# A change to a kernel

A Trainium2 kernel in raw Bass. Each change is traced through the code before it is run; then its result is given, and at the end why.

## The inputs

From the reference program:

~~~python
D_MODEL = 1024
BATCH = 1
SEQ = 1024
DEPTH = 1
N_HEADS = 8
HEAD_DIM = 64
ATTN_WIDTH = N_HEADS * HEAD_DIM
CONV_CH = D_MODEL - ATTN_WIDTH
IN_COLS = 2 * CONV_CH + 3 * ATTN_WIDTH
CONV_WIDTH = 31
ROT_DIM = HEAD_DIM // 4
ROPE_THETA = 500000.0
DILATED_PATTERNS = ((128, 1), (512, 4), (2048, 16))
N_EXPERTS = 32
TOP_K = 4
D_FF = D_MODEL
SWIGLU_LIMIT = 7.0
SWIGLU_ALPHA = 1.702
MOE_BLOCK = 128
NORM_EPS = 1e-6
kernel_name = "hybrid_conv_dilated_attn_moe_adaln"
F32 = jnp.float32
_drawn_inputs = setup_inputs
def setup_inputs(seed: int = 0) -> dict:
    key = jax.random.key(seed)
    ks = jax.random.split(key, 24)
    def nrm(k, shape, scale):
        return jax.random.normal(k, shape, F32) * scale
    x = nrm(ks[0], (BATCH, SEQ, D_MODEL), 1.0)
    c = nrm(ks[1], (BATCH, D_MODEL), 1.0)
    positions = (jax.random.randint(ks[2], (BATCH, 1), 0, 4096, dtype=jnp.int32)
                 + jnp.arange(SEQ, dtype=jnp.int32)[None, :])
    return {
        "x": x,
        "c": c,
        "positions": positions,
        "w_ada": nrm(ks[3], (DEPTH, D_MODEL, 6 * D_MODEL), 0.5 * D_MODEL ** -0.5),
        "b_ada": nrm(ks[4], (DEPTH, 6 * D_MODEL), 0.02),
        "g_mix": 1.0 + nrm(ks[5], (DEPTH, D_MODEL), 0.05),
        "w_in": nrm(ks[6], (DEPTH, D_MODEL, IN_COLS), D_MODEL ** -0.5),
        "conv_w": nrm(ks[7], (DEPTH, CONV_WIDTH, 1, CONV_CH), CONV_WIDTH ** -0.5),
        "conv_b": nrm(ks[8], (DEPTH, CONV_CH), 0.02),
        "conv_ln_g": 1.0 + nrm(ks[9], (DEPTH, CONV_CH), 0.05),
        "conv_ln_b": nrm(ks[10], (DEPTH, CONV_CH), 0.02),
        "w_out": nrm(ks[11], (DEPTH, D_MODEL, D_MODEL), D_MODEL ** -0.5),
        "g_ffn": 1.0 + nrm(ks[12], (DEPTH, D_MODEL), 0.05),
        "w_router": nrm(ks[13], (DEPTH, D_MODEL, N_EXPERTS), D_MODEL ** -0.5),
        "b_router": nrm(ks[14], (DEPTH, N_EXPERTS), 0.01),
        "w_gu": nrm(ks[15], (DEPTH, N_EXPERTS, D_MODEL, 2 * D_FF), D_MODEL ** -0.5),
        "b_gu": nrm(ks[16], (DEPTH, N_EXPERTS, 2 * D_FF), 0.02),
        "w_down": nrm(ks[17], (DEPTH, N_EXPERTS, D_FF, D_MODEL), D_FF ** -0.5),
        "b_down": nrm(ks[18], (DEPTH, N_EXPERTS, D_MODEL), 0.02),
        "g_final": 1.0 + nrm(ks[19], (D_MODEL,), 0.05),
    }
def setup_inputs(seed=0):
    import zlib
    import numpy as np
    out = dict(_drawn_inputs(seed))
    spreads = {}
    factors = {'g_mix': 3.934,
     'conv_b': 6.215,
     'conv_ln_g': 4.508,
     'conv_ln_b': 21.65,
     'b_router': 13.891,
     'b_gu': 8.0,
     'b_down': 24.442,
     'g_ffn': 2.859}
    for name, (base, spread) in spreads.items():
        noise = np.random.default_rng([zlib.crc32(name.encode()), seed]).standard_normal(out[name].shape)
        drawn = base * np.exp(spread * noise) if base else spread * noise
        out[name] = __import__('jax').numpy.asarray(drawn.astype(out[name].dtype))
    for name, factor in factors.items():
        out[name] = (out[name] * factor).astype(out[name].dtype)
    return out
~~~

## The kernel

This version passes the check below. Parts that the changes do not touch are left out, as marked.

~~~python
import math
from contextlib import ExitStack
import numpy as np
import concourse.bass as bass
from concourse import mybir
F32 = mybir.dt.float32
BF16 = mybir.dt.bfloat16
I32 = mybir.dt.int32
U32 = mybir.dt.uint32
ALU = mybir.AluOpType
ACT = mybir.ActivationFunctionType
AX_X = mybir.AxisListType.X
P = 128
T = 1024
TT = T // P
D = 1024
KD = D // P
HALF = 512
CH = 512
CT = CH // P
TAPS = 31
PADDED = T + TAPS - 1
HEADS = 8
HD = 64
ROT = 16
THETA = 500000.0
QT = HEADS * HD // P
NE = 32
TOPK = 4
LIMIT = 7.0
ALPHA = 1.702
EPS = 1e-6
PIECE = 256
SLOTS = 256
WIDTHS = tuple(range(64, SLOTS + 1, 32))
CLASSES = len(WIDTHS)
MORE = 16
VISITS = NE + MORE
NEVER = 8192.0
RING = 12
RING1 = 8
BIG = 1e30
FT = D // P
LINKS_PER_VISIT = 7
ROUND = 12582912.0
TWO_PI_A = 6.28125
TWO_PI_B = float(np.float32(round((2 * math.pi - 6.28125) * 2**20) / 2**20))
TWO_PI_C = float(2 * math.pi - TWO_PI_A - TWO_PI_B)
class Chain:
    def __init__(self, engine, sem):
        self.engine, self.sem, self.count, self.base = engine, sem, 0, 0
    def loop(self, turn, per):
        self.start, self.per = self.count, per
        self.base = turn * per
    def end(self, times):
        assert self.count - self.start == self.per, (self.count - self.start, self.per)
        self.base = (times - 1) * self.per
    def mark(self, ins):
        self.count += 1
        ins.then_inc(self.sem, 1)
    def wait(self):
        self.engine.wait_ge(self.sem, self.base + self.count)
    def __call__(self, ins):
        self.mark(ins)
        self.wait()
def decoder_layer(nc, x, c, positions, w_ada, b_ada, g_mix, w_in, conv_w, conv_b, conv_ln_g, conv_ln_b,
                  w_out, g_ffn, w_router, b_router, w_gu, b_gu, w_down, b_down, g_final, out):
    ctx = ExitStack()
    with ctx:
        def sb(name, shape, dt=F32):
            return ctx.enter_context(nc.sbuf_tensor(name, shape, dt))
        def sem(name):
            return ctx.enter_context(nc.semaphore(name))
        xn_rows = nc.dram_tensor("xn_rows", (T, D), F32).ap()
        sum_rows = nc.dram_tensor("sum_rows", (T + SLOTS, D), F32).ap()
        ring = sb("ring", [P, RING, KD, PIECE])
        high = ring[:, RING1:RING].rearrange("p s k n -> p (s k n)")
        qT = high[:, 0:QT * T].rearrange("p (f t) -> p f t", f=QT)
        kT = high[:, QT * T:2 * QT * T].rearrange("p (f t) -> p f t", f=QT)
        at_h = 0
        at_u = at_h + KD * T
        at_y = at_u + CT * PADDED
        at_v = at_y + CT * T
        at_trig = at_v + TT * HALF
        at_mask = at_trig + 2 * T
        arena = sb("arena", [P, at_mask + T])
        def part(start, size, **dims):
            view = arena[:, start:start + size]
            if dims:
                (name, n), = dims.items()
                view = view.rearrange(f"p ({name} n) -> p {name} n", **{name: n})
            return view
# ... lines 93 to 113 left out
        h2T = [part(at_v + i * D, D, k=KD) for i in range(2)]
        acc_sb = [part(at_v + 2 * D + i * D, D) for i in range(2)]
        square = part(at_trig, D)
        b_down_sb = arena[0:NE, at_trig + D:at_trig + 2 * D]
        gate2_b = part(at_u + 2 * D, D)
        g_cols = part(at_u + 3 * D, TT * NE * 4).bitcast(BF16).rearrange("p (t e n) -> p t e n", t=TT, e=NE)
        gates = part(at_mask, TT * NE, t=TT)
        place = part(at_mask + TT * NE, TT * NE, t=TT)
        g_rest = part(at_mask + 2 * TT * NE, TT * NE, t=TT)
        is_before = part(at_y, MORE * NE, o=MORE)
        more_before = part(at_y + MORE * NE, MORE * NE, o=MORE)
        xT = part(at_v, KD * SLOTS, k=KD)
        got = [part(at_v + 2 * D + b * D, D) for b in range(2)]
        actT = part(at_y, FT * SLOTS, k=FT)
        yT = part(at_y + FT * SLOTS, KD * SLOTS, k=KD)
        y_nat = [part(at_h + b * D, D) for b in range(2)]
        onehot = part(at_h + 2 * D, TT * SLOTS // 2).bitcast(BF16).rearrange("p (t n) -> p t n", t=TT)
        g_buf, u_buf, s_buf, t_buf = (part(at_h + 3 * D + i * 2 * SLOTS, 2 * SLOTS, k=2) for i in range(4))
        fin = part(at_u, 4 * D, t=4)
        fin_square = part(at_y, D)
        g_fin_b = part(at_v, D)
# ... lines 135 to 140 left out
        C_ADA, C_MIX, C_FFN, C_CB, C_LG, C_LB = 8, 56, 64, 72, 76, 80
        conv_cols = sb("conv_cols", [P, TAPS * CT])
        bgu = sb("bgu", [P, NE, 2 * FT])
# ... lines 144 to 182 left out
        bias_e = sb("bias_e", [P, 2 * FT])
# ... lines 184 to 186 left out
        look = sb("look", [P, 2, 2])
        here = sb("here", [P, 2, 2])
# ... lines 189 to 195 left out
        v_int = sb("v_int", [P, 2, VISITS + 1], I32)
        o_tmp = sb("o_tmp", [P, 4, MORE])
        n_vis = sb("n_vis", [P, 1], I32)
        bank = [ctx.enter_context(nc.psum_tensor(f"bank{i}", [P, HALF], F32)) for i in range(4)]
        wide = [ctx.enter_context(nc.psum_tensor(f"wide{i}", [P, 2 * HALF], F32)) for i in range(2)]
        def half(i):
            return bank[i][:, :] if i < 4 else wide[(i - 4) // 2][:, (i % 2) * HALF:(i % 2 + 1) * HALF]
        list_ps = half(7)[:, 0:16].rearrange("p (b n) -> p b n", b=2)
        names = """small_loaded consts_made idents_made iotas_made chain_pool chain_dve
# ... lines 205 to 209 left out
            gate2_loaded b_down_loaded mixed mix_read x1_made ssq2_made rstd2_made xn_made xn_turned h2_low h2_high
            logits_summed top_made exp4_made picked_made gatesT_made bd_summed bd_read acc_made
            placed counted settles tables_ready zeros_made
            list_made list_summed gather_ready gathered_a gathered_b x2_turned x2_made
            pair_summed g_made pair_read t_made s_made act_made y_summed y_copied y_turned y_made
            scattered_a scattered_b g_final_loaded fin_ssq fin_rstd fin_made""".split()
        S = {n: sem(n) for n in names}
        dense_loaded = [sem(f"dense_loaded{i}") for i in range(RING1)]
        x_loaded = [sem(f"x_loaded{t}") for t in range(TT)]
        x_back = [sem(f"x_back{b}") for b in range(2)]
        xn_stored = [sem(f"xn_stored{b}") for b in range(2)]
        acc_stored = [sem(f"acc_stored{b}") for b in range(2)]
        fin_loaded = [sem(f"fin_loaded{b}") for b in range(4)]
        fin_stored = [sem(f"fin_stored{b}") for b in range(4)]
        piece_loaded = [sem(f"piece_loaded{i}") for i in range(RING)]
        def columns(w, first):
            return w[:, first:first + PIECE].rearrange("(k p) n -> p k n", p=P)
        def rows(v, n=P):
            return v.rearrange("(q p) -> q p", p=n)
        dense = [(columns(w_ada, i * PIECE), "mod_summed", i + 1) for i in range(8)]
        AG = len(dense)
        dense += [(columns(w_in, first), "ag_summed", used)
                  for first, used in ((0, 7), (CH, 8), (PIECE, 15), (CH + PIECE, 16))]
        QK = len(dense)
# ... lines 234 to 237 left out
        dense += [(columns(w_ada, (20 + i) * PIECE), "gates_summed", 5 + i) for i in range(4)]
        OUT = len(dense)
        dense += [(columns(w_out, i * PIECE), "mixed", TT) for i in range(4)]
        def dense_piece(n):
            return ring[:, n % RING1]
        def ring_slot(i):
            return (i + 6) % RING
        block = ctx.enter_context(nc.Block())
        @block.sync
        def _(sp):
            for t in range(TT):
                sp.dma_start(x_in[:, t, :], x[t * P:(t + 1) * P, :]).then_inc(x_loaded[t], 16)
            for n, (src, _, _) in enumerate(dense):
                if n >= RING1:
                    sp.wait_ge(S[dense[n - RING1][1]], dense[n - RING1][2])
                sp.dma_start(dense_piece(n), src).then_inc(dense_loaded[n % RING1], 16)
            def expert_piece(e, i):
                w, first = (w_gu, (i // 2) * PIECE + (i % 2) * D) if i < 8 else (w_down, (i - 8) * PIECE)
                return w[bass.ds(e, 1), :, first:first + PIECE].rearrange("a (k p) n -> p (a k) n", p=P)
            for i in range(RING):
                slot = ring_slot(i)
                if slot < RING1:
                    last = max(n for n in range(len(dense)) if n % RING1 == slot)
                    sp.wait_ge(S[dense[last][1]], dense[last][2])
                else:
                    sp.wait_ge(S["scored"], TT * HEADS)
                sp.dma_start(ring[:, slot], expert_piece(0, i)).then_inc(piece_loaded[i], 16)
            sp.wait_ge(S["tables_ready"], 1)
            with sp.Fori(1, VISITS) as v:
                cls = sp.value_load(v_int[0:1, 1, bass.ds(v, 1)], min_val=0, max_val=CLASSES)
                with sp.If(cls > 0):
                    e = sp.value_load(v_int[0:1, 0, bass.ds(v, 1)], min_val=0, max_val=NE - 1)
                    for i in range(RING):
                        if i < 8:
                            sp.wait_ge(S["pair_summed"], v * FT + (2 * (i // 2 + 1) - FT))
                        else:
                            sp.wait_ge(S["y_summed"], v * KD + (2 * (i - 7) - KD))
                        sp.dma_start(ring[:, ring_slot(i)], expert_piece(e, i)).then_inc(piece_loaded[i], 16)
            for t in range(TT):
                sp.wait_ge(S["fin_made"], t + 1)
                sp.dma_start(out[t * P:(t + 1) * P, :], fin[:, t % 4, :]).then_inc(fin_stored[t % 4], 16)
            for b in range(4):
                sp.wait_ge(fin_stored[b], 16 * TT // 4)
        @block.gpsimd
        def _(pool):
            link = Chain(pool, S["chain_pool"])
            G = nc.gpsimd
            def diagonal(m, view, value, base, pattern):
                link(G.affine_select(out=view, in_=view, compare_op=ALU.not_equal, fill=value, base=base, pattern=pattern,
                                     channel_multiplier=1))
# ... lines 288 to 313 left out
            def rsqrt_mean(t, sums, mean, result, ready, done):
                pool.wait_ge(S[ready], t + 1)
                link(G.tensor_scalar(mean[:, t:t + 1], sums[:, t:t + 1], 1.0 / D, EPS, ALU.mult, ALU.add))
                G.tensor_tensor(result[:, t:t + 1], mean[:, t:t + 1], minus_half[:, :], ALU.pow).then_inc(S[done], 1)
            for t in range(TT):
                rsqrt_mean(t, ssq, mean_sq, rstd, "ssq_made", "rstd_made")
            def reload(t):
                pool.dma_start(x_again[:, t % 2, :], x[t * P:(t + 1) * P, :]).then_inc(x_back[t % 2], 16)
# ... lines 322 to 354 left out
            def settle(before=None):
                if before is not None:
                    pool.wait_ge(S["settles"], before)
                G.tensor_tensor(settled[:, :], minus_half[0:1, :], minus_half[0:1, :], ALU.add).then_inc(S["settles"], 1)
            def gather(n, before=None):
                pool.wait_ge(S["gather_ready"], n + 1)
                settle(before)
                for b, done in enumerate(("gathered_a", "gathered_b")):
                    pool.indirect_dma_start(got[b], None, xn_rows, bass.IndirectOffsetOnAxis(ap=gather_i[:, b:b + 1], axis=0),
                                            bounds_check=T - 1, oob_is_err=False).then_inc(S[done], 16)
            def scatter(n):
                for b, done in enumerate(("scattered_a", "scattered_b")):
                    pool.wait_ge(S["y_made"], n * 4 + (2 * b + 2))
                    settle(n * 3 + (b + 1))
                    pool.indirect_dma_start(sum_rows, bass.IndirectOffsetOnAxis(ap=scatter_i[:, b:b + 1], axis=0), y_nat[b], None,
                                            bounds_check=T + SLOTS - 1, oob_is_err=True, compute_op=ALU.add).then_inc(S[done], 16)
            gather(0)
            with pool.Fori(0, VISITS) as v:
                cls = pool.value_load(v_int[0:1, 1, bass.ds(v, 1)], min_val=0, max_val=CLASSES)
                with pool.If(cls > 0):
                    scatter(v)
                    gather(v + 1, v * 3 + 3)
            n = pool.value_load(n_vis[0:1, 0:1], min_val=NE, max_val=VISITS)
            scatter(n)
            pool.wait_ge(S["scattered_a"], n * 16 + 32)
            settle(n * 3 + 3)
            pool.wait_ge(S["scattered_b"], n * 16 + 32)
# ... lines 382 to 391 left out
        def _(act):
            A = nc.scalar
# ... lines 394 to 453 left out
            def copy_attn(qt):
                act.wait_ge(S["attn_turned"], qt + 1)
                A.copy(attnT[:, :, qt * P:(qt + 1) * P], half(3).rearrange("p (f t) -> p f t", f=QT)).then_inc(S["attn_made"], 1)
            ITEMS = TT * HEADS
# ... lines 458 to 484 left out
            def turn_x(n):
                for k in range(KD):
                    if k % 2 == 0:
                        act.wait_ge(S["x2_turned"], n * 4 + (k // 2 + 1))
                    ins = A.activation(xT[:, k, :], wide[0][:, (k % 4) * SLOTS:(k % 4 + 1) * SLOTS], ACT.Identity,
                                       scale=scale2[:, k:k + 1], bias=mod2[:, k:k + 1])
                    if k % 2:
                        ins.then_inc(S["x2_made"], 1)
            act.wait_ge(S["tables_ready"], 1)
            for m in range(2):
                A.copy(yT[:, m, 0:1], yT[:, m, 1:2]).then_inc(S["y_copied"], 1)
            turn_x(0)
            with act.Fori(0, VISITS) as v:
                cls = act.value_load(v_int[0:1, 1, bass.ds(v, 1)], min_val=0, max_val=CLASSES)
                with act.If(cls > 0):
                    for j in range(FT):
                        act.wait_ge(S["g_made"], v * FT + (j + 1))
                        A.activation(s_buf[:, j % 2, :], g_buf[:, j % 2, :], ACT.Sigmoid, scale=ALPHA).then_inc(S["s_made"], 1)
                    turn_x(v + 1)
                    for m in range(KD):
                        act.wait_ge(S["y_summed"], v * KD + (m + 1))
                        A.copy(yT[:, m, :], half(6 + m % 2)[:, 0:SLOTS]).then_inc(S["y_copied"], 1)
            for t in range(TT):
                act.wait_ge(fin_loaded[t % 4], 16 * (t // 4 + 1))
                if t >= 1:
# ... lines 510 to 512 left out
        def _(dve):
            link = Chain(dve, S["chain_dve"])
            V = nc.vector
# ... lines 516 to 640 left out
            ITEMS = TT * HEADS
# ... lines 642 to 759 left out
            link(V.tensor_copy(g_cols[:, :, :, 5], g_rest))
            for b in range(2):
                dve.wait_ge(acc_stored[b], 16 * TT // 2)
            for buf in (got[0], got[1], part(at_y, 4 * D)):
                V.memset(buf, 0.0)
            V.tensor_copy(here[:, 0, :], slot_id[:, :])
            link(V.memset(wide[1][:, :], 0.0))
            for ps in bank:
                V.memset(ps[:, :], 0.0).then_inc(S["pair_read"], 1)
            dve.wait_ge(S["pair_read"], 4)
            V.memset(o_tmp[:, 3, :], 0.0).then_inc(S["tables_ready"], 1)
            def write_list(n):
                e = dve.value_load(v_int[0:1, 0, bass.ds(n, 1)], min_val=0, max_val=NE - 1)
                V.tensor_copy(g_e[:, :, :], g_cols[:, :, bass.ds(e, 1), :].rearrange("p t a n -> p t (a n)"))
                link(V.tensor_scalar(place_e[:, :], place[:, :, bass.ds(e, 1)].rearrange("p t a -> p (t a)"),
                                     v_tab[:, 2, bass.ds(n, 1)], None, ALU.subtract))
                for t in range(TT):
                    ins = V.tensor_scalar(onehot[:, t, :], iota_b[:, :], place_e[:, t:t + 1], None, ALU.is_equal)
                ins.then_inc(S["list_made"], 1)
            def read_list(n):
                dve.wait_ge(S["list_summed"], n + 1)
                link(V.tensor_copy(list_sb[:, :, :], list_ps))
                V.tensor_tensor(look[:, 0, :], list_sb[:, :, 0], list_sb[:, :, 1], ALU.add)
                V.tensor_tensor(list_sb[:, :, 6], slot_id[:, :], list_sb[:, :, 2], ALU.mult)
                link(V.tensor_tensor(look[:, 1, :], list_sb[:, :, 3], list_sb[:, :, 4], ALU.add))
                V.tensor_tensor(list_sb[:, :, 7], slot_id[:, :], list_sb[:, :, 6], ALU.subtract)
                link(V.tensor_tensor(look[:, 1, :], look[:, 1, :], list_sb[:, :, 5], ALU.add))
                link(V.tensor_tensor(look[:, 0, :], look[:, 0, :], list_sb[:, :, 7], ALU.add))
                V.tensor_copy(gather_i[:, :], look[:, 0, :]).then_inc(S["gather_ready"], 1)
            def shift_lists(v):
                dve.wait_ge(S["scattered_a"], v * 16 + 16)
                dve.wait_ge(S["scattered_b"], v * 16 + 16)
                V.tensor_copy(scatter_i[:, :], here[:, 0, :])
                link(V.tensor_copy(gone_g[:, :], here[:, 1, :]))
            def y_out(n):
                for i in range(4):
                    b, h = i // 2, i % 2
                    dve.wait_ge(S["y_turned"], n * 4 + (i + 1))
                    hs = slice(h * HALF, (h + 1) * HALF)
                    V.scalar_tensor_tensor(out=y_nat[b][:, hs], in0=half(4 + h), scalar=gone_g[:, b:b + 1], in1=gate2_b[:, hs],
                                           op0=ALU.mult, op1=ALU.mult).then_inc(S["y_made"], 1)
            def finish_pair(v, j):
                dve.wait_ge(S["s_made"], v * FT + (j + 1))
                dve.wait_ge(S["t_made"], v * FT + (j + 1))
                V.tensor_tensor(actT[:, j, :], t_buf[:, j % 2, :], s_buf[:, j % 2, :], ALU.mult).then_inc(S["act_made"], 1)
            write_list(0)
            read_list(0)
            with dve.Fori(0, VISITS) as v:
                cls = dve.value_load(v_int[0:1, 1, bass.ds(v, 1)], min_val=0, max_val=CLASSES)
                with dve.If(cls > 0):
                    link.loop(v, LINKS_PER_VISIT)
                    e = dve.value_load(v_int[0:1, 0, bass.ds(v, 1)], min_val=0, max_val=NE - 1)
                    shift_lists(v)
                    V.tensor_copy(here[:, :, :], look[:, :, :])
                    link(V.tensor_copy(bias_e[:, :], bgu[:, bass.ds(e, 1), :].rearrange("p a j -> p (a j)")))
                    write_list(v + 1)
                    for j in range(FT):
                        if j == 2:
                            y_out(v)
                        if j == 4:
                            read_list(v + 1)
                        ps = bank[j % 4]
                        dve.wait_ge(S["pair_summed"], v * FT + (j + 1))
                        V.tensor_scalar(g_buf[:, j % 2, :], ps[:, 0:SLOTS], bias_e[:, j:j + 1], LIMIT, ALU.add,
                                        ALU.min).then_inc(S["g_made"], 1)
                        V.tensor_scalar(u_buf[:, j % 2, :], ps[:, SLOTS:2 * SLOTS], bias_e[:, FT + j:FT + j + 1], LIMIT + 1,
                                        ALU.add, ALU.min).then_inc(S["pair_read"], 1)
                        if j >= 1:
                            finish_pair(v, j - 1)
                        dve.wait_ge(S["pair_read"], v * FT + (j + 5))
                        V.scalar_tensor_tensor(out=t_buf[:, j % 2, :], in0=u_buf[:, j % 2, :], scalar=1.0 - LIMIT, in1=g_buf[:, j % 2, :],
                                               op0=ALU.max, op1=ALU.mult).then_inc(S["t_made"], 1)
                    finish_pair(v, FT - 1)
            n = dve.value_load(n_vis[0:1, 0:1], min_val=NE, max_val=VISITS)
            link.end(n)
            shift_lists(n)
# ... lines 836 to 842 left out
        def _(pe):
            M = nc.tensor
            def piece(n):
                pe.wait_ge(dense_loaded[n % RING1], 16 * (n // RING1 + 1))
                return dense_piece(n)
            def product(ps, pairs):
                pairs = list(pairs)
                for i, (w, m) in enumerate(pairs):
                    ins = M.matmul(ps, w, m, start=i == 0, stop=i == len(pairs) - 1)
                return ins
# ... lines 853 to 867 left out
            def mod_rows(first):
                for i in range(4):
                    w = piece(first + i)
                    product(wide[0][:, i * PIECE:(i + 1) * PIECE], ((c_bc[:, k, :], w[:, k, :]) for k in range(KD))).then_inc(S["gates_summed"], 1)
# ... lines 872 to 930 left out
            ITEMS = TT * HEADS
# ... lines 932 to 1019 left out
            def make_list(n):
                pe.wait_ge(S["list_made"], n + 1)
                for b in range(2):
                    ins = product(list_ps[:, b, :], ((onehot[:, t, b * P:(b + 1) * P], g_e[:, t, :]) for t in range(TT)))
                ins.then_inc(S["list_summed"], 1)
            def turn_x(n, first):
                pe.wait_ge(S["gathered_a"], n * 16 + 16)
                pe.wait_ge(S["gathered_b"], n * 16 + 16)
                for q in range(4):
                    if q >= 2:
                        pe.wait_ge(S["x2_made"], n * 4 + (q - 1))
                    elif not first:
                        pe.wait_ge(S["y_made"], n * 4 + (q - 1))
                    for k in (2 * q, 2 * q + 1):
                        for b in range(2):
                            at = (k % 4) * SLOTS + b * P
                            ins = M.transpose(wide[0][:, at:at + P], got[b][:, k * P:(k + 1) * P], ident[:, :])
                    ins.then_inc(S["x2_turned"], 1)
            def turn_y(n):
                pe.wait_ge(S["y_copied"], n * KD + 2)
                pe.wait_ge(S["x2_made"], n * 4 + 4)
                for i in range(4):
                    b, h = i // 2, i % 2
                    if i >= 2:
                        pe.wait_ge(S["y_made"], n * 4 + (i - 1))
                    for m in range(4):
                        ins = M.transpose(half(4 + h)[:, m * P:(m + 1) * P], yT[:, 4 * h + m, b * P:(b + 1) * P], ident[:, :])
                    ins.then_inc(S["y_turned"], 1)
            def visit(v, n):
                for j in range(FT):
                    if j == 0:
                        pe.wait_ge(S["x2_made"], v * 4 + 4)
                    if j == 2:
                        turn_y(v)
                    if j == 4:
                        make_list(v + 1)
                    if j % 2 == 0:
                        pe.wait_ge(piece_loaded[j], v * 16 + 16)
                        pe.wait_ge(piece_loaded[j + 1], v * 16 + 16)
                    pe.wait_ge(S["pair_read"], v * FT + (j + 1))
                    for half_p in range(2):
                        w = ring[:, ring_slot(2 * (j // 2) + half_p)]
                        ins = product(bank[j % 4][:, half_p * SLOTS:half_p * SLOTS + n],
                                      ((w[:, k, (j % 2) * P:(j % 2 + 1) * P], xT[:, k, 0:n]) for k in range(KD)))
                    ins.then_inc(S["pair_summed"], 1)
                turn_x(v + 1, False)
                pe.wait_ge(S["act_made"], v * FT + FT)
                for m in range(KD):
                    if m % 2 == 0:
                        pe.wait_ge(piece_loaded[8 + m // 2], v * 16 + 16)
                    pe.wait_ge(S["y_copied"], v * KD + (m + 1))
                    if m == 1:
                        pe.wait_ge(S["gather_ready"], v + 2)
                    w = ring[:, ring_slot(8 + m // 2)]
                    product(half(6 + m % 2)[:, 0:n],
                            ((w[:, k, (m % 2) * P:(m % 2 + 1) * P], actT[:, k, 0:n]) for k in range(FT))).then_inc(S["y_summed"], 1)
            pe.wait_ge(S["tables_ready"], 1)
            make_list(0)
            turn_x(0, True)
# ... lines 1079 to 1085 left out
_IN = ("x", "c", "positions", "w_ada", "b_ada", "g_mix", "w_in", "conv_w", "conv_b", "conv_ln_g", "conv_ln_b", "w_out", "g_ffn",
       "w_router", "b_router", "w_gu", "b_gu", "w_down", "b_down", "g_final")
_SHAPES = {"x": (T, D), "w_ada": (D, 6 * D), "w_in": (D, 2 * CH + 3 * HEADS * HD), "w_out": (D, D), "w_router": (D, NE),
           "w_gu": (NE, D, 2 * D), "w_down": (NE, D, D), "b_down": (NE, D)}
def kernel(**inputs):
# ... lines 1091 to 1094 left out
    for name in _IN:
# ... lines 1096 to 1098 left out
        views.append(nc.dram_tensor(f"in_{name}", a.shape, mybir.dt.from_np(a.dtype), kind="ExternalInput").ap())
    out = nc.dram_tensor("out", (T, D), F32, kind="ExternalOutput").ap()
# ... lines 1101 to 1104 left out
~~~

## The check

Each version is built for the chip and then run in the instruction-level simulator with its race detector on. The run must end, and the outputs must be finite and agree with the reference within bounds. A version can fail by a data race, a semaphore race, a deadlock, NaN or inf, wrong values, a read of memory that it has not written, or a refusal by the build. The simulator fills memory that was never written with NaN and refuses most reads of bytes that still belong to an earlier tile.

## Change 1, to the kernel above

~~~diff
--- before.py
+++ after.py
@@ -4,6 +4,7 @@
 import concourse.bass as bass
 from concourse import mybir
 F32 = mybir.dt.float32
+F32R = mybir.dt.float32r
 BF16 = mybir.dt.bfloat16
 I32 = mybir.dt.int32
 U32 = mybir.dt.uint32
@@ -37,10 +38,15 @@
 MORE = 16
 VISITS = NE + MORE
 NEVER = 8192.0
-RING = 12
-RING1 = 8
+PIECES = 12
+RING = 8
+RAW = 4
+UNIT = 128
+UNITS = PIECES * PIECE // UNIT
+PAIRS = 8
 BIG = 1e30
 FT = D // P
+FEW = 128
 LINKS_PER_VISIT = 7
 ROUND = 12582912.0
 TWO_PI_A = 6.28125
@@ -52,6 +58,8 @@
     def loop(self, turn, per):
         self.start, self.per = self.count, per
         self.base = turn * per
+    def again(self):
+        self.count = self.start
     def end(self, times):
         assert self.count - self.start == self.per, (self.count - self.start, self.per)
         self.base = (times - 1) * self.per
@@ -73,19 +81,27 @@
             return ctx.enter_context(nc.semaphore(name))
         xn_rows = nc.dram_tensor("xn_rows", (T, D), F32).ap()
         sum_rows = nc.dram_tensor("sum_rows", (T + SLOTS, D), F32).ap()
-        ring = sb("ring", [P, RING, KD, PIECE])
-        high = ring[:, RING1:RING].rearrange("p s k n -> p (s k n)")
-        qT = high[:, 0:QT * T].rearrange("p (f t) -> p f t", f=QT)
-        kT = high[:, QT * T:2 * QT * T].rearrange("p (f t) -> p f t", f=QT)
+        with ExitStack() as dense_only:
+            ring = dense_only.enter_context(nc.sbuf_tensor("ring", [P, RING, KD, PIECE], F32))
+            qk = dense_only.enter_context(nc.sbuf_tensor("qk", [P, 2, QT, T], F32))
+            first_part = dense_only.enter_context(nc.sbuf_tensor("first_part", [P, KD * T], F32))
+        qT, kT = qk[:, 0], qk[:, 1]
+        raw = sb("raw", [P, RAW, KD, PIECE])
+        w_hi = sb("w_hi", [P, PAIRS, KD, UNIT], F32R)
+        w_lo = sb("w_lo", [P, PAIRS, KD, UNIT], F32R)
+        x_hi = sb("x_hi", [P, KD, SLOTS], F32R)
+        x_lo = sb("x_lo", [P, KD, SLOTS], F32R)
+        act_hi = sb("act_hi", [P, FT, SLOTS], F32R)
+        act_lo = sb("act_lo", [P, FT, SLOTS], F32R)
         at_h = 0
         at_u = at_h + KD * T
         at_y = at_u + CT * PADDED
         at_v = at_y + CT * T
         at_trig = at_v + TT * HALF
         at_mask = at_trig + 2 * T
-        arena = sb("arena", [P, at_mask + T])
+        arena = sb("arena", [P, at_mask + T - at_u])
         def part(start, size, **dims):
-            view = arena[:, start:start + size]
+            view = first_part[:, start:start + size] if start < at_u else arena[:, start - at_u:start - at_u + size]
             if dims:
                 (name, n), = dims.items()
                 view = view.rearrange(f"p ({name} n) -> p {name} n", **{name: n})
@@ -114,7 +130,7 @@
         h2T = [part(at_v + i * D, D, k=KD) for i in range(2)]
         acc_sb = [part(at_v + 2 * D + i * D, D) for i in range(2)]
         square = part(at_trig, D)
-        b_down_sb = arena[0:NE, at_trig + D:at_trig + 2 * D]
+        b_down_sb = arena[0:NE, at_trig + D - at_u:at_trig + 2 * D - at_u]
         gate2_b = part(at_u + 2 * D, D)
         g_cols = part(at_u + 3 * D, TT * NE * 4).bitcast(BF16).rearrange("p (t e n) -> p t e n", t=TT, e=NE)
         gates = part(at_mask, TT * NE, t=TT)
@@ -122,13 +138,13 @@
         g_rest = part(at_mask + 2 * TT * NE, TT * NE, t=TT)
         is_before = part(at_y, MORE * NE, o=MORE)
         more_before = part(at_y + MORE * NE, MORE * NE, o=MORE)
-        xT = part(at_v, KD * SLOTS, k=KD)
+        xT = part(at_u, KD * SLOTS, k=KD)
+        y_nat = [part(at_v + b * D, D) for b in range(2)]
         got = [part(at_v + 2 * D + b * D, D) for b in range(2)]
-        actT = part(at_y, FT * SLOTS, k=FT)
-        yT = part(at_y + FT * SLOTS, KD * SLOTS, k=KD)
-        y_nat = [part(at_h + b * D, D) for b in range(2)]
-        onehot = part(at_h + 2 * D, TT * SLOTS // 2).bitcast(BF16).rearrange("p (t n) -> p t n", t=TT)
-        g_buf, u_buf, s_buf, t_buf = (part(at_h + 3 * D + i * 2 * SLOTS, 2 * SLOTS, k=2) for i in range(4))
+        yT = part(at_y, KD * SLOTS, k=KD)
+        g_buf, u_buf, s_buf, t_buf = (part(at_y + KD * SLOTS + i * 2 * SLOTS, 2 * SLOTS, k=2) for i in range(4))
+        onehot = part(at_trig, TT * SLOTS // 2).bitcast(BF16).rearrange("p (t n) -> p t n", t=TT)
+        zeros = part(at_trig + D, SLOTS)
         fin = part(at_u, 4 * D, t=4)
         fin_square = part(at_y, D)
         g_fin_b = part(at_v, D)
@@ -210,18 +226,18 @@
             gate2_loaded b_down_loaded mixed mix_read x1_made ssq2_made rstd2_made xn_made xn_turned h2_low h2_high
             logits_summed top_made exp4_made picked_made gatesT_made bd_summed bd_read acc_made
             placed counted settles tables_ready zeros_made
-            list_made list_summed gather_ready gathered_a gathered_b x2_turned x2_made
-            pair_summed g_made pair_read t_made s_made act_made y_summed y_copied y_turned y_made
+            list_made list_summed gather_ready gathered_a gathered_b x2_turned x2_made x_hi_made x_lo_made
+            w_hi_made w_lo_dve w_lo_pool pair_summed g_made pair_read t_made s_made p_made act_made y_summed y_copied y_turned y_made
             scattered_a scattered_b g_final_loaded fin_ssq fin_rstd fin_made""".split()
         S = {n: sem(n) for n in names}
-        dense_loaded = [sem(f"dense_loaded{i}") for i in range(RING1)]
+        dense_loaded = [sem(f"dense_loaded{i}") for i in range(RING)]
         x_loaded = [sem(f"x_loaded{t}") for t in range(TT)]
         x_back = [sem(f"x_back{b}") for b in range(2)]
         xn_stored = [sem(f"xn_stored{b}") for b in range(2)]
         acc_stored = [sem(f"acc_stored{b}") for b in range(2)]
         fin_loaded = [sem(f"fin_loaded{b}") for b in range(4)]
         fin_stored = [sem(f"fin_stored{b}") for b in range(4)]
-        piece_loaded = [sem(f"piece_loaded{i}") for i in range(RING)]
+        raw_loaded = [sem(f"raw_loaded{i}") for i in range(RAW)]
         def columns(w, first):
             return w[:, first:first + PIECE].rearrange("(k p) n -> p k n", p=P)
         def rows(v, n=P):
@@ -238,41 +254,55 @@
         dense += [(columns(w_ada, (20 + i) * PIECE), "gates_summed", 5 + i) for i in range(4)]
         OUT = len(dense)
         dense += [(columns(w_out, i * PIECE), "mixed", TT) for i in range(4)]
-        def dense_piece(n):
-            return ring[:, n % RING1]
-        def ring_slot(i):
-            return (i + 6) % RING
+        def dense_slot(n):
+            return (n + 2) % RING
+        def piece_of(u):
+            return (2 * (u // 4) + u % 2, (u // 2) % 2) if u < 2 * FT else (8 + (u - 2 * FT) // 2, u % 2)
+        def on_pool(u):
+            return u % 4 == 3
+        def made_dve(u):
+            return u + 1 - (u + 1) // 4
+        def made_pool(u):
+            return (u + 1) // 4
+        def unit_raw(u):
+            i, h = piece_of(u)
+            return raw[:, i % RAW, :, h * UNIT:(h + 1) * UNIT]
+        DVE_UNITS, POOL_UNITS = made_dve(UNITS - 1), made_pool(UNITS - 1)
+        few_classes = WIDTHS.index(FEW) + 1
         block = ctx.enter_context(nc.Block())
         @block.sync
         def _(sp):
             for t in range(TT):
                 sp.dma_start(x_in[:, t, :], x[t * P:(t + 1) * P, :]).then_inc(x_loaded[t], 16)
             for n, (src, _, _) in enumerate(dense):
-                if n >= RING1:
-                    sp.wait_ge(S[dense[n - RING1][1]], dense[n - RING1][2])
-                sp.dma_start(dense_piece(n), src).then_inc(dense_loaded[n % RING1], 16)
+                if n >= RING:
+                    sp.wait_ge(S[dense[n - RING][1]], dense[n - RING][2])
+                sp.dma_start(ring[:, dense_slot(n)], src).then_inc(dense_loaded[n % RING], 16)
             def expert_piece(e, i):
                 w, first = (w_gu, (i // 2) * PIECE + (i % 2) * D) if i < 8 else (w_down, (i - 8) * PIECE)
                 return w[bass.ds(e, 1), :, first:first + PIECE].rearrange("a (k p) n -> p (a k) n", p=P)
-            for i in range(RING):
-                slot = ring_slot(i)
-                if slot < RING1:
-                    last = max(n for n in range(len(dense)) if n % RING1 == slot)
-                    sp.wait_ge(S[dense[last][1]], dense[last][2])
+            for i in range(RAW):
+                last = max(n for n in range(len(dense)) if dense_slot(n) == i)
+                sp.wait_ge(S[dense[last][1]], dense[last][2])
+                sp.dma_start(raw[:, i], expert_piece(0, i)).then_inc(raw_loaded[i], 16)
+            def load(v, e, i):
+                old = (i - RAW) % PIECES
+                last = max(u for u in range(UNITS) if piece_of(u)[0] == old)
+                if on_pool(last):
+                    sp.wait_ge(S["w_lo_pool"], v * POOL_UNITS + made_pool(last))
                 else:
-                    sp.wait_ge(S["scored"], TT * HEADS)
-                sp.dma_start(ring[:, slot], expert_piece(0, i)).then_inc(piece_loaded[i], 16)
+                    sp.wait_ge(S["w_lo_dve"], v * DVE_UNITS + made_dve(last))
+                sp.dma_start(raw[:, i % RAW], expert_piece(e, i)).then_inc(raw_loaded[i % RAW], 16)
             sp.wait_ge(S["tables_ready"], 1)
-            with sp.Fori(1, VISITS) as v:
+            with sp.Fori(0, VISITS) as v:
                 cls = sp.value_load(v_int[0:1, 1, bass.ds(v, 1)], min_val=0, max_val=CLASSES)
                 with sp.If(cls > 0):
                     e = sp.value_load(v_int[0:1, 0, bass.ds(v, 1)], min_val=0, max_val=NE - 1)
-                    for i in range(RING):
-                        if i < 8:
-                            sp.wait_ge(S["pair_summed"], v * FT + (2 * (i // 2 + 1) - FT))
-                        else:
-                            sp.wait_ge(S["y_summed"], v * KD + (2 * (i - 7) - KD))
-                        sp.dma_start(ring[:, ring_slot(i)], expert_piece(e, i)).then_inc(piece_loaded[i], 16)
+                    for i in range(RAW, PIECES):
+                        load(v, e, i)
+                    following = sp.value_load(v_int[0:1, 0, bass.ds(v + 1, 1)], min_val=0, max_val=NE - 1)
+                    for i in range(RAW):
+                        load(v, following, i)
             for t in range(TT):
                 sp.wait_ge(S["fin_made"], t + 1)
                 sp.dma_start(out[t * P:(t + 1) * P, :], fin[:, t % 4, :]).then_inc(fin_stored[t % 4], 16)
@@ -356,6 +386,15 @@
                 if before is not None:
                     pool.wait_ge(S["settles"], before)
                 G.tensor_tensor(settled[:, :], minus_half[0:1, :], minus_half[0:1, :], ALU.add).then_inc(S["settles"], 1)
+            def split_low(v, u):
+                pool.wait_ge(S["w_lo_dve"], v * DVE_UNITS + made_dve(u - 1))
+                pool.wait_ge(S["w_hi_made"], v * UNITS + (u + 1))
+                G.tensor_tensor(w_lo[:, u % PAIRS], unit_raw(u), w_hi[:, u % PAIRS], ALU.subtract).then_inc(S["w_lo_pool"], 1)
+            def split_act(v, j, width):
+                pool.wait_ge(S["p_made"], v * FT + (j + 1))
+                link(G.tensor_tensor(act_hi[:, j, 0:width], t_buf[:, j % 2, 0:width], zeros[:, 0:width], ALU.add))
+                G.tensor_tensor(act_lo[:, j, 0:width], t_buf[:, j % 2, 0:width], act_hi[:, j, 0:width],
+                                ALU.subtract).then_inc(S["act_made"], 1)
             def gather(n, before=None):
                 pool.wait_ge(S["gather_ready"], n + 1)
                 settle(before)
@@ -369,12 +408,31 @@
                     pool.indirect_dma_start(sum_rows, bass.IndirectOffsetOnAxis(ap=scatter_i[:, b:b + 1], axis=0), y_nat[b], None,
                                             bounds_check=T + SLOTS - 1, oob_is_err=True, compute_op=ALU.add).then_inc(S[done], 16)
             gather(0)
+            for u in range(PAIRS):
+                if on_pool(u):
+                    split_low(0, u)
             with pool.Fori(0, VISITS) as v:
                 cls = pool.value_load(v_int[0:1, 1, bass.ds(v, 1)], min_val=0, max_val=CLASSES)
-                with pool.If(cls > 0):
-                    scatter(v)
-                    gather(v + 1, v * 3 + 3)
+                link.loop(v, FT)
+                for width, holds in ((FEW, (cls > 0) & (cls <= few_classes)), (SLOTS, cls > few_classes)):
+                    link.again()
+                    with pool.If(holds):
+                        for j in range(FT):
+                            if j == 3:
+                                scatter(v)
+                            if j == 5:
+                                gather(v + 1, v * 3 + 3)
+                            if j >= 1:
+                                split_act(v, j - 1, width)
+                            for u in (2 * j + PAIRS, 2 * j + PAIRS + 1):
+                                if on_pool(u):
+                                    split_low(v, u)
+                        split_act(v, FT - 1, width)
+                        for u in range(PAIRS):
+                            if on_pool(u):
+                                split_low(v + 1, u)
             n = pool.value_load(n_vis[0:1, 0:1], min_val=NE, max_val=VISITS)
+            link.end(n)
             scatter(n)
             pool.wait_ge(S["scattered_a"], n * 16 + 32)
             settle(n * 3 + 3)
@@ -490,20 +548,33 @@
                                        scale=scale2[:, k:k + 1], bias=mod2[:, k:k + 1])
                     if k % 2:
                         ins.then_inc(S["x2_made"], 1)
+                act.wait_ge(S["x2_made"], n * 4 + 4)
+                A.copy(x_hi[:, :, :], xT[:, :, :]).then_inc(S["x_hi_made"], 1)
+            def split_high(v, u):
+                i = piece_of(u)[0]
+                act.wait_ge(raw_loaded[i % RAW], v * (16 * PIECES // RAW) + 16 * (i // RAW + 1))
+                A.copy(w_hi[:, u % PAIRS], unit_raw(u)).then_inc(S["w_hi_made"], 1)
             act.wait_ge(S["tables_ready"], 1)
             for m in range(2):
                 A.copy(yT[:, m, 0:1], yT[:, m, 1:2]).then_inc(S["y_copied"], 1)
-            turn_x(0)
+            for u in range(PAIRS):
+                split_high(0, u)
+                if u == PAIRS // 2 - 1:
+                    turn_x(0)
             with act.Fori(0, VISITS) as v:
                 cls = act.value_load(v_int[0:1, 1, bass.ds(v, 1)], min_val=0, max_val=CLASSES)
-                with act.If(cls > 0):
-                    for j in range(FT):
-                        act.wait_ge(S["g_made"], v * FT + (j + 1))
-                        A.activation(s_buf[:, j % 2, :], g_buf[:, j % 2, :], ACT.Sigmoid, scale=ALPHA).then_inc(S["s_made"], 1)
-                    turn_x(v + 1)
-                    for m in range(KD):
-                        act.wait_ge(S["y_summed"], v * KD + (m + 1))
-                        A.copy(yT[:, m, :], half(6 + m % 2)[:, 0:SLOTS]).then_inc(S["y_copied"], 1)
+                for width, holds in ((FEW, (cls > 0) & (cls <= few_classes)), (SLOTS, cls > few_classes)):
+                    with act.If(holds):
+                        for j in range(FT):
+                            act.wait_ge(S["g_made"], v * FT + (j + 1))
+                            A.activation(s_buf[:, j % 2, 0:width], g_buf[:, j % 2, 0:width], ACT.Sigmoid, scale=ALPHA).then_inc(S["s_made"], 1)
+                            split_high(v, 2 * j + PAIRS)
+                            split_high(v, 2 * j + PAIRS + 1)
+                        turn_x(v + 1)
+                        for m in range(KD):
+                            act.wait_ge(S["y_summed"], v * KD + (m + 1))
+                            A.copy(yT[:, m, 0:width], half(6 + m % 2)[:, 0:width]).then_inc(S["y_copied"], 1)
+                            split_high(v + 1, m)
             for t in range(TT):
                 act.wait_ge(fin_loaded[t % 4], 16 * (t // 4 + 1))
                 if t >= 1:
@@ -760,7 +831,7 @@
             link(V.tensor_copy(g_cols[:, :, :, 5], g_rest))
             for b in range(2):
                 dve.wait_ge(acc_stored[b], 16 * TT // 2)
-            for buf in (got[0], got[1], part(at_y, 4 * D)):
+            for buf in (got[0], got[1], part(at_y, KD * SLOTS), zeros):
                 V.memset(buf, 0.0)
             V.tensor_copy(here[:, 0, :], slot_id[:, :])
             link(V.memset(wide[1][:, :], 0.0))
@@ -798,38 +869,60 @@
                     hs = slice(h * HALF, (h + 1) * HALF)
                     V.scalar_tensor_tensor(out=y_nat[b][:, hs], in0=half(4 + h), scalar=gone_g[:, b:b + 1], in1=gate2_b[:, hs],
                                            op0=ALU.mult, op1=ALU.mult).then_inc(S["y_made"], 1)
-            def finish_pair(v, j):
+            def finish_pair(v, j, width):
                 dve.wait_ge(S["s_made"], v * FT + (j + 1))
                 dve.wait_ge(S["t_made"], v * FT + (j + 1))
-                V.tensor_tensor(actT[:, j, :], t_buf[:, j % 2, :], s_buf[:, j % 2, :], ALU.mult).then_inc(S["act_made"], 1)
+                V.tensor_tensor(t_buf[:, j % 2, 0:width], t_buf[:, j % 2, 0:width], s_buf[:, j % 2, 0:width],
+                                ALU.mult).then_inc(S["p_made"], 1)
+            def split_low(v, u):
+                if not on_pool(u):
+                    dve.wait_ge(S["w_hi_made"], v * UNITS + (u + 1))
+                    V.tensor_tensor(w_lo[:, u % PAIRS], unit_raw(u), w_hi[:, u % PAIRS], ALU.subtract).then_inc(S["w_lo_dve"], 1)
+            def split_x(n):
+                dve.wait_ge(S["x_hi_made"], n + 1)
+                V.tensor_tensor(x_lo[:, :, :], xT[:, :, :], x_hi[:, :, :], ALU.subtract).then_inc(S["x_lo_made"], 1)
             write_list(0)
             read_list(0)
+            for u in range(PAIRS):
+                split_low(0, u)
+                if u == PAIRS // 2 - 1:
+                    split_x(0)
             with dve.Fori(0, VISITS) as v:
                 cls = dve.value_load(v_int[0:1, 1, bass.ds(v, 1)], min_val=0, max_val=CLASSES)
-                with dve.If(cls > 0):
-                    link.loop(v, LINKS_PER_VISIT)
-                    e = dve.value_load(v_int[0:1, 0, bass.ds(v, 1)], min_val=0, max_val=NE - 1)
-                    shift_lists(v)
-                    V.tensor_copy(here[:, :, :], look[:, :, :])
-                    link(V.tensor_copy(bias_e[:, :], bgu[:, bass.ds(e, 1), :].rearrange("p a j -> p (a j)")))
-                    write_list(v + 1)
-                    for j in range(FT):
-                        if j == 2:
-                            y_out(v)
-                        if j == 4:
-                            read_list(v + 1)
-                        ps = bank[j % 4]
-                        dve.wait_ge(S["pair_summed"], v * FT + (j + 1))
-                        V.tensor_scalar(g_buf[:, j % 2, :], ps[:, 0:SLOTS], bias_e[:, j:j + 1], LIMIT, ALU.add,
-                                        ALU.min).then_inc(S["g_made"], 1)
-                        V.tensor_scalar(u_buf[:, j % 2, :], ps[:, SLOTS:2 * SLOTS], bias_e[:, FT + j:FT + j + 1], LIMIT + 1,
-                                        ALU.add, ALU.min).then_inc(S["pair_read"], 1)
-                        if j >= 1:
-                            finish_pair(v, j - 1)
-                        dve.wait_ge(S["pair_read"], v * FT + (j + 5))
-                        V.scalar_tensor_tensor(out=t_buf[:, j % 2, :], in0=u_buf[:, j % 2, :], scalar=1.0 - LIMIT, in1=g_buf[:, j % 2, :],
-                                               op0=ALU.max, op1=ALU.mult).then_inc(S["t_made"], 1)
-                    finish_pair(v, FT - 1)
+                link.loop(v, LINKS_PER_VISIT)
+                for width, holds in ((FEW, (cls > 0) & (cls <= few_classes)), (SLOTS, cls > few_classes)):
+                    link.again()
+                    with dve.If(holds):
+                        e = dve.value_load(v_int[0:1, 0, bass.ds(v, 1)], min_val=0, max_val=NE - 1)
+                        shift_lists(v)
+                        V.tensor_copy(here[:, :, :], look[:, :, :])
+                        link(V.tensor_copy(bias_e[:, :], bgu[:, bass.ds(e, 1), :].rearrange("p a j -> p (a j)")))
+                        write_list(v + 1)
+                        for j in range(FT):
+                            if j == 2:
+                                y_out(v)
+                            if j == 4:
+                                read_list(v + 1)
+                            ps = bank[j % 4]
+                            dve.wait_ge(S["pair_summed"], v * FT + (j + 1))
+                            V.tensor_scalar(g_buf[:, j % 2, 0:width], ps[:, 0:width], bias_e[:, j:j + 1], LIMIT, ALU.add,
+                                            ALU.min).then_inc(S["g_made"], 1)
+                            V.tensor_scalar(u_buf[:, j % 2, 0:width], ps[:, SLOTS:SLOTS + width], bias_e[:, FT + j:FT + j + 1], LIMIT + 1,
+                                            ALU.add, ALU.min).then_inc(S["pair_read"], 1)
+                            if j >= 1:
+                                finish_pair(v, j - 1, width)
+                            if j >= 2:
+                                dve.wait_ge(S["act_made"], v * FT + (j - 1))
+                            dve.wait_ge(S["pair_read"], v * FT + (j + 5))
+                            V.scalar_tensor_tensor(out=t_buf[:, j % 2, 0:width], in0=u_buf[:, j % 2, 0:width], scalar=1.0 - LIMIT,
+                                                   in1=g_buf[:, j % 2, 0:width], op0=ALU.max, op1=ALU.mult).then_inc(S["t_made"], 1)
+                            split_low(v, 2 * j + PAIRS)
+                            split_low(v, 2 * j + PAIRS + 1)
+                        finish_pair(v, FT - 1, width)
+                        for m in range(PAIRS):
+                            split_low(v + 1, m)
+                            if m == 2:
+                                split_x(v + 1)
             n = dve.value_load(n_vis[0:1, 0:1], min_val=NE, max_val=VISITS)
             link.end(n)
             shift_lists(n)
@@ -843,8 +936,8 @@
         def _(pe):
             M = nc.tensor
             def piece(n):
-                pe.wait_ge(dense_loaded[n % RING1], 16 * (n // RING1 + 1))
-                return dense_piece(n)
+                pe.wait_ge(dense_loaded[n % RING], 16 * (n // RING + 1))
+                return ring[:, dense_slot(n)]
             def product(ps, pairs):
                 pairs = list(pairs)
                 for i, (w, m) in enumerate(pairs):
@@ -1045,34 +1138,35 @@
                     for m in range(4):
                         ins = M.transpose(half(4 + h)[:, m * P:(m + 1) * P], yT[:, 4 * h + m, b * P:(b + 1) * P], ident[:, :])
                     ins.then_inc(S["y_turned"], 1)
+            def unit_split(v, u):
+                if on_pool(u):
+                    pe.wait_ge(S["w_lo_pool"], v * POOL_UNITS + made_pool(u))
+                else:
+                    pe.wait_ge(S["w_lo_dve"], v * DVE_UNITS + made_dve(u))
+            def split_product(ps, u, hi, lo, n):
+                s = u % PAIRS
+                return product(ps, ((w[:, s, k, :], m[:, k, 0:n]) for k in range(KD) for w, m in ((w_hi, hi), (w_hi, lo), (w_lo, hi))))
             def visit(v, n):
                 for j in range(FT):
                     if j == 0:
-                        pe.wait_ge(S["x2_made"], v * 4 + 4)
+                        pe.wait_ge(S["x_lo_made"], v + 1)
                     if j == 2:
                         turn_y(v)
                     if j == 4:
                         make_list(v + 1)
-                    if j % 2 == 0:
-                        pe.wait_ge(piece_loaded[j], v * 16 + 16)
-                        pe.wait_ge(piece_loaded[j + 1], v * 16 + 16)
                     pe.wait_ge(S["pair_read"], v * FT + (j + 1))
                     for half_p in range(2):
-                        w = ring[:, ring_slot(2 * (j // 2) + half_p)]
-                        ins = product(bank[j % 4][:, half_p * SLOTS:half_p * SLOTS + n],
-                                      ((w[:, k, (j % 2) * P:(j % 2 + 1) * P], xT[:, k, 0:n]) for k in range(KD)))
+                        unit_split(v, 2 * j + half_p)
+                        ins = split_product(bank[j % 4][:, half_p * SLOTS:half_p * SLOTS + n], 2 * j + half_p, x_hi, x_lo, n)
                     ins.then_inc(S["pair_summed"], 1)
                 turn_x(v + 1, False)
                 pe.wait_ge(S["act_made"], v * FT + FT)
                 for m in range(KD):
-                    if m % 2 == 0:
-                        pe.wait_ge(piece_loaded[8 + m // 2], v * 16 + 16)
+                    unit_split(v, 2 * FT + m)
                     pe.wait_ge(S["y_copied"], v * KD + (m + 1))
                     if m == 1:
                         pe.wait_ge(S["gather_ready"], v + 2)
-                    w = ring[:, ring_slot(8 + m // 2)]
-                    product(half(6 + m % 2)[:, 0:n],
-                            ((w[:, k, (m % 2) * P:(m % 2 + 1) * P], actT[:, k, 0:n]) for k in range(FT))).then_inc(S["y_summed"], 1)
+                    split_product(half(6 + m % 2)[:, 0:n], 2 * FT + m, act_hi, act_lo, n).then_inc(S["y_summed"], 1)
             pe.wait_ge(S["tables_ready"], 1)
             make_list(0)
             turn_x(0, True)
~~~

### Trace

1. Hunks in order.
- Constants: `F32R`, `PIECES=12`, `RING=8`, `RAW=4`, `UNIT=128`, `UNITS=24`, `PAIRS=8`, `FEW=128`. `Chain` gains `again`.
- SBUF: `ring`, `qk`, `first_part` are allocated and released; `raw`, `w_hi`, `w_lo`, `x_hi`, `x_lo`, `act_hi`, `act_lo` follow. `arena` loses its first KD*T floats.
- Views: `xT` to at_u, `y_nat` to at_v, `yT` and g/u/s/t buffers to at_y, `onehot` and `zeros` to at_trig.
- Semaphores: `raw_loaded` (4) replaces `piece_loaded` (12), six names are new.
- SP: pieces go into 4 raw slots, gated by `w_lo_*`.
- Pool: `split_low`, `split_act`; scatter and gather sit at j=3 and j=5; two width branches.
- ACT: `split_high`, `x_hi` copy, width branches.
- DVE: `zeros` memset, in-place product, `split_low`, `split_x`, width branches.
- PE: three products per k, waits on the split units.

2. Space. Released: ring 8*8*256*4 = 65,536 bytes, qk 32,768, first_part 32,768, together 131,072. New: raw 32,768, w_hi 32,768, w_lo 32,768, four x/act tensors 8,192 each = 32,768, together 131,072. The old ring (98,304) plus the 32,768 cut from arena is the same figure. No growth. The semaphore count falls by two.

3. Do the new tensors overwrite live dense data? If released space is reused in order, raw[i] is ring slot i, w_hi slots 4..7, w_lo is qk, and the rest is first_part. SP waits for `last` with `dense_slot(n) == i` before each raw load. The final four w_out pieces are listed with "mixed"; ACT's first `w_hi` write comes after `tables_ready`, which DVE raises once `acc_stored` is full. Some dense entries and lines 93 to 113 are left out; nothing printed conflicts.

4. Relocated views. xT takes at_u..+2048, ending where `gate2_b` starts. yT takes at_y..+2048 and the four 512-float buffers reach at_y+4096 = CT*T. y_nat ends where `got` starts. onehot ends at at_trig+1024; `zeros` covers part of `b_down_sb`, whose use precedes `acc_stored`. Any xn staging near at_u must be stored before `gather(0)` can be valid, and turn_x(0) follows that gather. `is_before` dies before the memset. At the tail, `g_fin_b` shares bytes with y_nat[0]; its load is left out, but SP's printed code has none, and pool's printed waits require both final scatters complete before lines 382 to 391. `fin` covers xT: DVE's last split_x(n) precedes shift_lists(n) and the final y output that `scatter(n)` awaits. DVE's queue is strict FIFO by the Trainium skill's PSUM page, so that reader is past.

5. Raw counts. Units 0..7 use pieces 0,1,0,1,2,3,2,3; units 8..15 use 4,5,4,5,6,7,6,7; units 16..23 use 8,8,9,9,10,10,11,11. `raw_loaded` waits for v*48 + 16*(i//4+1): piece 0 at v=0 needs 16, piece 4 needs 32, piece 8 needs 48, piece 0 at v=1 needs 64. Each slot gets three loads per visit, so this matches. Does load(v,e,5) wait for all readers of piece 1, units 1 and 3? It waits `w_lo_pool >= 6v+1`; Pool's unit 3 first waited `w_lo_dve >= 18v+3`, covering units 0 to 2, and each subtract waited for `w_hi_made`. For piece 0, made_dve(2)=3. For pieces 8..11 the last units are 17, 19, 21, 23, with the same cover. Two loads on one semaphore are never in flight together, since the later one depends on a consumer of the former.

6. Reuse of w_hi/w_lo slots. ACT writes units 2j+8 and 2j+9 after `g_made` v*8+j+1, itself after `pair_summed` for j; PE has finished slots 2j%8 and the next. At j=7 units 22, 23 replace 14, 15. For the next visit `split_high(v + 1, m)` follows `y_summed` v*8+m+1, so unit 16+m is consumed. The lo writers wait for `w_hi_made`, so they inherit this. PE waits only for lo, which implies hi.

7. x operands. ACT's turn_x(v+1) is after g_made of j=7, hence PE's last x_hi/x_lo read of visit v. `x_lo` waits `x_hi_made` v+2. The xT overwrite is after split_x(v), because PE waited `x_lo_made` v+1. The copy's own read waits `x2_made` n*4+4.

8. Activation buffers. At j, DVE rewrites t_buf[j%2] after `act_made` v*8+j-1, which covers Pool's reads for j-2. At j=0 of the next visit PE has already waited for all eight act_made. The in-place product waits `t_made` and `s_made`. s_buf at j+2 is written after g_made j+2, which DVE issues after finish_pair(j). act_hi of the next visit is written after p_made, which follows PE's down products. Pool's add followed by subtract on act_hi is separated by `link`.

9. Can the engines block each other? Pool j=1: split_act(0), unit 11. j=3: scatter(v) needs y_made v*4+2 and +4, raised at DVE's j=2 with PE's turn_y. DVE at j=4 needs act_made count 3, split_act(2), which Pool runs right after that scatter. Pool j=5: gather needs gather_ready v+2 from DVE's j=4. Unit 23 needs piece 11, whose slot is freed by unit 15, which Pool did at j=3. turn_x(v+1) on PE needs that gather; the down phase needs all act_made, and Pool's split_act(7) needs only unit 23 done before it. DVE after unit 2 of v+1 waits x_hi_made, which ACT makes before its y copies. No cycle. Settles remain three per visit: 3v+1, 3v+2, 3v+3.

10. Chains. Pool: `again` resets both branches to the start and each makes 8 links, so `end` accepts FT. DVE: shift 1, bias 1, write_list 1, read_list 4 = 7 = `LINKS_PER_VISIT`. Just one branch runs per visit.

11. Widths. WIDTHS.index(128)+1 = 3, so classes 1..3 (n 64, 96, 128) use width 128 and the others 256. PE reads act_hi[:, k, 0:n] with n ≤ width, all written. DVE may read bank columns n..width: those were zeroed by the memsets and later hold finite sums. yT columns beyond width are zero or old finite values, and `gone_g` and the dump rows were already handling unused slots. `zeros` is written before `tables_ready`.

12. SP reads v_int at v+1 ≤ 48, and the table has VISITS+1 = 49 columns; write_list(v + 1) already reads the same entry under the same range check. PE's class dispatch is left out.

13. Legality and values. Pool touches SBUF only (raw, t_buf, zeros, w/act tensors). Both matmul operands are F32R and every one is written by an engine into an F32R tensor. hi*hi + hi*lo + lo*hi drops only lo*lo, so precision stays near fp32. Inputs of each two-source op start at partition 0. The Trainium skill does not say how F32R rounds on a write, nor whether the builder accepts `&` between conditions; these are the remaining doubts.

14. Weighing: no printed line yields a race, a cycle or an unwritten read. The riskiest new access is DMA into a raw slot while three engines read it, closed by `pool.wait_ge(S["w_lo_dve"], v * DVE_UNITS + made_dve(u - 1))` together with the SP wait. The forecast is a pass, with residual risk in the early release of the dense tensors and F32R rules.

Verdict before the run: it passes the check (chance of passing: 80 in 100).

### Result

The version passed the check.

## Why change 1 passed

A near version deadlocked:

~~~text
DeadlockException: Deadlock detected!
simulate(): machine quiescent with 14 timeline(s) still parked — deadlock:
  Core 0: PL waits for an instruction of its own.
  The program has branches, so an instruction said to be still to come may never run.
  Core 0: PL is stuck at I-913 (TensorTensor, kernel.py:347): chain_pool (Sem104) is 287 and must be >= 415. PL I-917 (TensorScalarPtr, kernel.py:346) would add 1, but comes 2 instructions after this wait, on the same engine; 6 more instructions would add to it.
  Core 0: PE is stuck 
~~~

From that version to this one:

~~~diff
--- before.py
+++ after.py
@@ -433,4 +433,5 @@
                                 split_low(v + 1, u)
             n = pool.value_load(n_vis[0:1, 0:1], min_val=NE, max_val=VISITS)
+            link.end(n)
             scatter(n)
             pool.wait_ge(S["scattered_a"], n * 16 + 32)
~~~

The easiest break is Pool's new completion count. Inside the visit loop, `link.loop(v, FT)` makes every wait relative to `turn * per`, eight links per visit. `again` resets the count so that two alternative branches cost one visit's eight.

After the loop the number of visits really made is `n`, at most 48, while the loop runs over `VISITS` and skips class 0. `link.end(n)` sets the base to `(times - 1) * self.per`.

The near version lacks that line, so its base kept the loop variable. Its Pool stuck at a TensorTensor, likely the `pow` in a final `rsqrt_mean` (that call is left out). `chain_pool` was 287 and had to be 415. The gap is 128 = 16 * 8: sixteen visits demanded that never ran. The remaining increments, I-917 and 6 more, are 7 and sit behind the wait on the same engine.

With the line the first tail wait is for 287, which is already met. This rule comes from the code, and the message confirms it. Before change 1 Pool's loop made no links, so its base stayed 0; DVE had its own `link.end(n)`.

On a chip. No chip run of this version is shown, and a pass in the simulator leaves that open.

The trace in hindsight. The forecast was right. Step 10 came nearest: it checked eight links per branch and that `end` accepts `FT`. It treated `end` as an assertion and never followed the base into the tail waits, where the near version stopped.

Step 9 is false in "needs only unit 23 done before it": `split_act` also waits for `S["p_made"]` at v*8+8. No cycle follows.

Steps 3 and 4 rested partly on left-out lines (dense entries, the use of `b_down_sb`, the load of `g_fin_b`), and step 3 on an assumed order of space reuse. The pass settles, for the build and simulator, the doubts about `&` in conditions and F32R writes.

To carry over. When a change adds counted links inside a loop whose turns may be skipped at run time, check that the counter's base is reset from the number of turns really made before the first wait after the loop.
